# Rescheduling the second half of the modulation-row matmuls over attention steps and PSUM banks

A Trainium2 kernel in raw Bass, reviewed for correctness before it was run.

## The reference

~~~python
import math
import jax, jax.numpy as jnp
from jax import lax
import numpy as np
D_MODEL = 1024
BATCH = 1
SEQ = 128
DEPTH = 2
DEC_BATCH = 1
DEC_SEQ = 512
PAST_LEN = 256
GRID_W = 64
Q_BLOCK = 128
ROPE_THETA = 10000.0
EPS = 1e-6
N_MOD = 6
HEAD_DIM = 64
MIX_W = D_MODEL
MLA_HEADS = 6
MLA_NOPE = 32
MLA_ROPE = 32
MLA_V = 64
KV_RANK = 128
GQA_HEADS = 6
GQA_KV_HEADS = 2
GQA_GROUP = GQA_HEADS // GQA_KV_HEADS
DIFF_HEADS = 4
DIFF_QK = 32
DIFF_V = 64
MLA_W = MLA_HEADS * MLA_V
GQA_W = GQA_HEADS * HEAD_DIM
DIFF_W = DIFF_HEADS * DIFF_V
IN_SIZES = (MLA_HEADS * (MLA_NOPE + MLA_ROPE), KV_RANK, MLA_ROPE,
            GQA_HEADS * HEAD_DIM, GQA_KV_HEADS * HEAD_DIM, GQA_KV_HEADS * HEAD_DIM,
            DIFF_HEADS * 2 * DIFF_QK, DIFF_HEADS * 2 * DIFF_QK, DIFF_HEADS * DIFF_V)
IN_COLS = sum(IN_SIZES)
N_GROUPS = 4
EXPERTS_PER_GROUP = 4
N_EXPERTS = N_GROUPS * EXPERTS_PER_GROUP
TOP_K = 2
D_FF_EXPERT = 256
kernel_name = 'hybrid_diffusion_prefix_trunk_step'
def rms_norm(x, g):
    xf = x.astype(jnp.float32)
    y = xf * lax.rsqrt(jnp.mean(xf * xf, axis=-1, keepdims=True) + EPS)
    return (y * g.astype(jnp.float32)).astype(x.dtype)
def axial_rope(n_tokens, rot_dim):
    rows = n_tokens // GRID_W
    row = jnp.repeat(jnp.arange(rows, dtype=jnp.float32), GRID_W)
    col = jnp.tile(jnp.arange(GRID_W, dtype=jnp.float32), rows)
    quarter = rot_dim // 4
    inv = ROPE_THETA ** (-jnp.arange(quarter, dtype=jnp.float32) / quarter)
    ang = jnp.concatenate([row[:, None] * inv, col[:, None] * inv], axis=-1)
    return jnp.cos(ang), jnp.sin(ang)
def apply_rope(x, cos, sin):
    half = x.shape[-1] // 2
    shape = (cos.shape[0],) + (1,) * (x.ndim - 3) + (half,)
    cos = cos.reshape(shape).astype(x.dtype)
    sin = sin.reshape(shape).astype(x.dtype)
    x1, x2 = x[..., :half], x[..., half:]
    return jnp.concatenate([x1 * cos - x2 * sin, x1 * sin + x2 * cos], axis=-1)
def attend(q, k, v):
    B, Sq, KH, G, dk = q.shape
    dv = v.shape[-1]
    nb = Sq // Q_BLOCK
    scale = dk ** -0.5
    qb = jnp.moveaxis(q.reshape(B, nb, Q_BLOCK, KH, G, dk), 1, 0)
    def one(qblk):
        s = jnp.einsum('bqhgd,bkhd->bhgqk', qblk, k).astype(jnp.float32) * scale
        p = jax.nn.softmax(s, axis=-1)
        return jnp.einsum('bhgqk,bkhe->bqhge', p.astype(v.dtype), v)
    o = lax.map(one, qb)
    return jnp.moveaxis(o, 0, 1).reshape(B, Sq, KH, G, dv)
def split_cols(z):
    out, start = [], 0
    for size in IN_SIZES:
        out.append(z[..., start:start + size])
        start += size
    return out
def token_tensors(h, w_in, kv_g, qn_g, kn_g, rope):
    B, S, _ = h.shape
    z = jnp.einsum('bsd,de->bse', h, w_in)
    pa, pckv, pkr, pqg, pkg, pvg, pqd, pkd, pvd = split_cols(z)
    q_a = pa.reshape(B, S, MLA_HEADS, MLA_NOPE + MLA_ROPE)
    ckv = rms_norm(pckv, kv_g)
    k_rope = pkr
    q_g = rms_norm(pqg.reshape(B, S, GQA_KV_HEADS, GQA_GROUP, HEAD_DIM), qn_g)
    k_g = rms_norm(pkg.reshape(B, S, GQA_KV_HEADS, HEAD_DIM), kn_g)
    v_g = pvg.reshape(B, S, GQA_KV_HEADS, HEAD_DIM)
    q_d = pqd.reshape(B, S, DIFF_HEADS, 2, DIFF_QK)
    k_d = pkd.reshape(B, S, DIFF_HEADS, 2, DIFF_QK)
    v_d = pvd.reshape(B, S, DIFF_HEADS, DIFF_V)
    if rope is not None:
        (c32, s32), (c64, s64) = rope
        q_a = jnp.concatenate([q_a[..., :MLA_NOPE], apply_rope(q_a[..., MLA_NOPE:], c32, s32)], axis=-1)
        k_rope = apply_rope(k_rope, c32, s32)
        q_g = apply_rope(q_g, c64, s64)
        k_g = apply_rope(k_g, c64, s64)
        q_d = apply_rope(q_d, c32, s32)
        k_d = apply_rope(k_d, c32, s32)
    return (q_a, q_g, q_d), (ckv, k_rope, k_g, v_g, k_d, v_d)
def mix(qs, kvs, w_uk, w_uv, lam_p, diff_g, lam_init, w_out):
    q_a, q_g, q_d = qs
    ckv, k_rope, k_g, v_g, k_d, v_d = kvs
    B, S = q_a.shape[:2]
    Sk = ckv.shape[1]
    k_nope = jnp.einsum('bkr,rhd->bkhd', ckv, w_uk)
    v_a = jnp.einsum('bkr,rhe->bkhe', ckv, w_uv)
    k_a = jnp.concatenate([k_nope, jnp.broadcast_to(k_rope[:, :, None, :], (B, Sk, MLA_HEADS, MLA_ROPE))], axis=-1)
    o_a = attend(q_a[:, :, :, None, :], k_a, v_a).reshape(B, S, MLA_W)
    o_g = attend(q_g, k_g, v_g).reshape(B, S, GQA_W)
    lp = lam_p.astype(jnp.float32)
    lam = jnp.exp(jnp.sum(lp[0] * lp[1])) - jnp.exp(jnp.sum(lp[2] * lp[3])) + lam_init
    o1 = attend(q_d[:, :, :, 0:1, :], k_d[:, :, :, 0], v_d)[:, :, :, 0]
    o2 = attend(q_d[:, :, :, 1:2, :], k_d[:, :, :, 1], v_d)[:, :, :, 0]
    o_d = rms_norm(o1.astype(jnp.float32) - lam * o2.astype(jnp.float32), diff_g) * (1.0 - lam_init)
    o_d = o_d.astype(o1.dtype).reshape(B, S, DIFF_W)
    o = jnp.concatenate([o_a, o_g, o_d], axis=-1)
    return jnp.einsum('bse,ed->bsd', o, w_out)
def hier_moe(h, w_grp, b_grp, w_rtr, b_rtr, w_gate, w_up, w_down):
    B, S, D = h.shape
    t = h.reshape(B * S, D)
    T = t.shape[0]
    g_prob = jax.nn.softmax((t @ w_grp + b_grp).astype(jnp.float32), axis=-1)
    g_top, g_idx = lax.top_k(g_prob, 1)
    e_logits = (t @ w_rtr + b_rtr).astype(jnp.float32).reshape(T, N_GROUPS, EXPERTS_PER_GROUP)
    e_sel = jnp.take_along_axis(e_logits, jnp.broadcast_to(g_idx[:, :, None], (T, 1, EXPERTS_PER_GROUP)), axis=1)[:, 0]
    e_top, e_idx = lax.top_k(jax.nn.softmax(e_sel, axis=-1), TOP_K)
    e_top = e_top / jnp.sum(e_top, axis=-1, keepdims=True)
    expert_id = g_idx * EXPERTS_PER_GROUP + e_idx
    weights = g_top * e_top
    gates = jnp.sum(jax.nn.one_hot(expert_id, N_EXPERTS, dtype=jnp.float32) * weights[..., None], axis=1)
    a = jnp.einsum('td,edf->tef', t, w_gate)
    u = jnp.einsum('td,edf->tef', t, w_up)
    hid = jax.nn.silu(a) * u * gates.astype(t.dtype)[..., None]
    y = jnp.einsum('tef,efd->td', hid, w_down)
    return y.reshape(B, S, D)
def block(x, cond, i, rope, ctx_kv, p):
    (norm1_g, norm2_g, w_mod, b_mod, w_in, kv_g, w_uk, w_uv, qn_g, kn_g, diff_lambda, diff_g, w_out,
     w_grp, b_grp, w_rtr, b_rtr, w_gate, w_up, w_down) = p
    mod = (jnp.einsum('bd,de->be', jax.nn.silu(cond), w_mod[i]) + b_mod[i]).reshape(cond.shape[0], N_MOD, D_MODEL)[:, :, None, :]
    shift1, scale1, gate1, shift2, scale2, gate2 = (mod[:, j] for j in range(N_MOD))
    h = rms_norm(x, norm1_g[i]) * (1 + scale1) + shift1
    qs, kv = token_tensors(h, w_in[i], kv_g[i], qn_g[i], kn_g[i], rope)
    if ctx_kv is None:
        kv_read = kv
    else:
        kv_read = tuple(jnp.concatenate([cached, own], axis=1) for cached, own in zip(ctx_kv, kv))
    lam_init = 0.8 - 0.6 * math.exp(-0.3 * i)
    x = x + gate1 * mix(qs, kv_read, w_uk[i], w_uv[i], diff_lambda[i], diff_g[i], lam_init, w_out[i])
    h = rms_norm(x, norm2_g[i]) * (1 + scale2) + shift2
    x = x + gate2 * hier_moe(h, w_grp[i], b_grp[i], w_rtr[i], b_rtr[i], w_gate[i], w_up[i], w_down[i])
    return x, kv
def setup_inputs(seed: int = 0) -> dict:
    key = jax.random.key(seed)
    ks = jax.random.split(key, 32)
    n = lambda k, shape, s=1.0: jax.random.normal(k, shape, jnp.float32) * s
    D = D_MODEL
    return {
        'x_prompt': n(ks[0], (BATCH, SEQ, D)),
        'x_sample': n(ks[1], (DEC_BATCH, DEC_SEQ, D)),
        'c': n(ks[2], (DEC_BATCH, D)),
        'cache_mla_ckv': n(ks[3], (DEC_BATCH, DEPTH, PAST_LEN, KV_RANK)),
        'cache_mla_krope': n(ks[4], (DEC_BATCH, DEPTH, PAST_LEN, MLA_ROPE)),
        'cache_gqa_k': n(ks[5], (DEC_BATCH, DEPTH, PAST_LEN, GQA_KV_HEADS, HEAD_DIM)),
        'cache_gqa_v': n(ks[6], (DEC_BATCH, DEPTH, PAST_LEN, GQA_KV_HEADS, HEAD_DIM)),
        'cache_diff_k': n(ks[7], (DEC_BATCH, DEPTH, PAST_LEN, DIFF_HEADS, 2, DIFF_QK)),
        'cache_diff_v': n(ks[8], (DEC_BATCH, DEPTH, PAST_LEN, DIFF_HEADS, DIFF_V)),
        'c_ctx': n(ks[9], (D,)),
        'norm1_g': 1.0 + n(ks[10], (DEPTH, D), 0.1),
        'norm2_g': 1.0 + n(ks[11], (DEPTH, D), 0.1),
        'w_mod': n(ks[12], (DEPTH, D, N_MOD * D), D ** -0.5),
        'b_mod': n(ks[13], (DEPTH, N_MOD * D), 0.02),
        'w_in': n(ks[14], (DEPTH, D, IN_COLS), D ** -0.5),
        'mla_kv_norm_g': 1.0 + n(ks[15], (DEPTH, KV_RANK), 0.1),
        'mla_w_uk': n(ks[16], (DEPTH, KV_RANK, MLA_HEADS, MLA_NOPE), KV_RANK ** -0.5),
        'mla_w_uv': n(ks[17], (DEPTH, KV_RANK, MLA_HEADS, MLA_V), KV_RANK ** -0.5),
        'gqa_q_norm_g': 1.0 + n(ks[18], (DEPTH, HEAD_DIM), 0.1),
        'gqa_k_norm_g': 1.0 + n(ks[19], (DEPTH, HEAD_DIM), 0.1),
        'diff_lambda': n(ks[20], (DEPTH, 4, DIFF_QK), 0.1),
        'diff_norm_g': 1.0 + n(ks[21], (DEPTH, DIFF_V), 0.1),
        'w_out': n(ks[22], (DEPTH, MIX_W, D), MIX_W ** -0.5),
        'moe_w_group': n(ks[23], (DEPTH, D, N_GROUPS), D ** -0.5),
        'moe_b_group': n(ks[24], (DEPTH, N_GROUPS), 0.01),
        'moe_w_router': n(ks[25], (DEPTH, D, N_EXPERTS), D ** -0.5),
        'moe_b_router': n(ks[26], (DEPTH, N_EXPERTS), 0.01),
        'moe_w_gate': n(ks[27], (DEPTH, N_EXPERTS, D, D_FF_EXPERT), D ** -0.5),
        'moe_w_up': n(ks[28], (DEPTH, N_EXPERTS, D, D_FF_EXPERT), D ** -0.5),
        'moe_w_down': n(ks[29], (DEPTH, N_EXPERTS, D_FF_EXPERT, D), D_FF_EXPERT ** -0.5),
        'final_norm_g': 1.0 + n(ks[30], (D,), 0.1),
    }
def reference(x_prompt, x_sample, c, cache_mla_ckv, cache_mla_krope, cache_gqa_k, cache_gqa_v,
              cache_diff_k, cache_diff_v, c_ctx, norm1_g, norm2_g, w_mod, b_mod, w_in,
              mla_kv_norm_g, mla_w_uk, mla_w_uv, gqa_q_norm_g, gqa_k_norm_g, diff_lambda, diff_norm_g,
              w_out, moe_w_group, moe_b_group, moe_w_router, moe_b_router, moe_w_gate, moe_w_up,
              moe_w_down, final_norm_g):
    p = (norm1_g, norm2_g, w_mod, b_mod, w_in, mla_kv_norm_g, mla_w_uk, mla_w_uv, gqa_q_norm_g,
         gqa_k_norm_g, diff_lambda, diff_norm_g, w_out, moe_w_group, moe_b_group, moe_w_router,
         moe_b_router, moe_w_gate, moe_w_up, moe_w_down)
    x = x_prompt
    ctx_states = []
    for i in range(DEPTH):
        x, kv = block(x, c_ctx[None, :], i, None, None, p)
        ctx_states.append(kv)
    y_prompt = rms_norm(x, final_norm_g)
    new_mla_ckv = jnp.stack([s[0] for s in ctx_states], axis=1)
    new_mla_krope = jnp.stack([s[1] for s in ctx_states], axis=1)
    new_gqa_k = jnp.stack([s[2] for s in ctx_states], axis=1)
    new_gqa_v = jnp.stack([s[3] for s in ctx_states], axis=1)
    new_diff_k = jnp.stack([s[4] for s in ctx_states], axis=1)
    new_diff_v = jnp.stack([s[5] for s in ctx_states], axis=1)
    n_lat = x_sample.shape[1]
    rope = (axial_rope(n_lat, MLA_ROPE), axial_rope(n_lat, HEAD_DIM))
    caches = (cache_mla_ckv, cache_mla_krope, cache_gqa_k, cache_gqa_v, cache_diff_k, cache_diff_v)
    x = x_sample
    for i in range(DEPTH):
        ctx_kv = tuple(cch[:, i] for cch in caches)
        x, _ = block(x, c, i, rope, ctx_kv, p)
    y_sample = rms_norm(x, final_norm_g)
    return (y_prompt, y_sample, new_mla_ckv, new_mla_krope, new_gqa_k, new_gqa_v, new_diff_k, new_diff_v)
_drawn_inputs = setup_inputs
def setup_inputs(seed=0):
    import zlib
    import numpy as np
    out = dict(_drawn_inputs(seed))
    spreads = {}
    factors = {'gqa_q_norm_g': 5.699, 'moe_b_group': 4.474, 'moe_b_router': 3.398}
    for name, (base, spread) in spreads.items():
        noise = np.random.default_rng([zlib.crc32(name.encode()), seed]).standard_normal(out[name].shape)
        drawn = base * np.exp(spread * noise) if base else spread * noise
        out[name] = __import__('jax').numpy.asarray(drawn.astype(out[name].dtype))
    for name, factor in factors.items():
        out[name] = (out[name] * factor).astype(out[name].dtype)
    return out
~~~

## The kernel before

This version passed the check below.

Parts that the change does not touch are left out, as marked.

~~~python
from contextlib import ExitStack, nullcontext
import numpy as np
import concourse.bass as bass
from concourse import mybir
F32 = mybir.dt.float32
I32 = mybir.dt.int32
BF16 = mybir.dt.bfloat16
ALU = mybir.AluOpType
ACT = mybir.ActivationFunctionType
AX = mybir.AxisListType
P = 128
D = 1024
KC = D // P
DEPTH = 2
T_CTX, T_LAT, PAST = 128, 512, 256
NT = (T_CTX + T_LAT) // P
EPS = 1e-6
GRID_W = 64
ROPE_THETA = 10000.0
RANK = 128
HM, HG, GKV, GJ, HD = 6, 6, 2, 3, 4
FF = 256
NE, NGRP, EPG = 16, 4, 4
BLK = [(0, 512), (512, 928), (928, 1440), (1440, 1952)]
N_PAIR = 2 * NT * P
HALF = P // 2
N_ET = ((N_PAIR + NE * HALF) // HALF - 1 + 1) // 2
N_HALF = 2 * N_ET
C_MAX = NT * P // HALF
N_SLOT = N_ET * P
MIN_ET = -(-N_PAIR // P)
EI_RING, EI_ARENA, EI_FORM, EI_LAST, EI_DONE = (N_ET * k for k in range(5))
EI_USED = EI_DONE + NE
N_SMALL_IN = 20
N_SMALL_FIRST = 12
N_SMALL_KEYS = 9
NU = 2 + NT
KCOL = [0, 128, 768, 256, 384, 512, 640]
SEEN = [0, 1, 3, 4, 5, 6]
KEYS = NU * P
N_PR = 10
N_U = 8
MAPS = 2 * N_PR
def pair_of(p):
    if p < 6:
        return p, min(p, 3), (0, 64), 64, 64 ** -0.5
    h = p - 6
    r = 64 * (h % 2)
    return 6 + h // 2, 4 + h // 2, (r, r + 32), 32, 32 ** -0.5
UNIT_OF = {0: 0, 1: 1, 2: 2, 3: 3, 4: 4, 5: 5, 7: 6, 9: 7}
def value_columns(u):
    if u < 3:
        return 128 * u, 128 * u + 64
    if u < 6:
        return 384, 448
    return 512 + 128 * (u - 6), 576 + 128 * (u - 6)
WO_COLS = [(0, 384), (384, 768), (768, 1024)]
RING = 4
N_MOD = 12
MOD_FIRST = 4
MOD_CTX = 4
MOD_LAT = MOD_FIRST + MOD_CTX
def mod_of_step(k):
    if k in range(3, 3 + 2 * MOD_CTX, 2):
        return MOD_FIRST + (k - 3) // 2
    return MOD_LAT + k - 10 if 10 <= k < 10 + N_MOD - MOD_LAT else None
LATE = (3, 2, 0, 1)
def expert_at(q):
    return q % NGRP * EPG + q // NGRP
EVEN_SLOTS = (LATE[0], LATE[2])
def step_tables():
    at = [LATE[x % RING] for x in range(NE)] + [0]
    a, form = [], []
    for x in range(NE):
        odd, even = (x, x + 1) if x % 2 else (x + 1, x)
        a += [at[x], at[odd]]
        form += [2, EVEN_SLOTS.index(LATE[even % RING])]
    out = np.zeros((2, 2, NE), np.float32)
    for k, g in enumerate((a, form)):
        for x in range(NE - 1):
            out[k, 1, x] = g[2 * x + 1] - g[2 * x]
            out[k, 0, x] = g[2 * x + 2] - g[2 * x + 1]
    return out
def ring_uses():
    uses = [("mod", 0, j, j) for j in range(MOD_FIRST)]
    for l in range(DEPTH):
        uses += [("in", l, b, b) for b in range(len(BLK))]
        uses += [("mod", l, j, (j - MOD_FIRST) % 3) for j in range(MOD_FIRST, N_MOD)]
        uses += [("out", l, b, (b + N_MOD - MOD_FIRST) % 3) for b in range(len(WO_COLS))]
        if l + 1 < DEPTH:
            uses += [("mod", l + 1, j, LATE[j]) for j in range(MOD_FIRST)]
        uses += [("moe", l, e, LATE[e]) for e in range(RING)]
    return uses
USES = ring_uses()
USE_AT = {u[:3]: g for g, u in enumerate(USES)}
SLOT_AT = {u[:3]: u[3] for u in USES}
USE_BEFORE = [max((h for h in range(g) if USES[h][3] == u[3]), default=None) for g, u in enumerate(USES)]
USE_CUM = [16 * sum({"moe": 0, "out": 4}.get(v[0], 1) for v in USES[:g + 1] if v[3] == u[3])
           for g, u in enumerate(USES)]
def trunk(nc, a, o):
    def scratch(name, shape, dt=F32):
        return nc.dram_tensor(name, shape, dt).ap()
# ... lines 103 to 106 left out
    with ctx:
        def sb(name, cols, dt=F32):
            return ctx.enter_context(nc.sbuf_tensor(name, [P, cols], dt))
        def sem(name):
            return ctx.enter_context(nc.semaphore(name))
# ... lines 112 to 157 left out
        ps = ctx.enter_context(nc.psum_tensor("ps", [P, 8, 512], F32))
# ... lines 159 to 163 left out
        V = arena[:, V0:V0 + NU * 768].rearrange("p (u n) -> p u n", u=NU)
# ... lines 165 to 210 left out
        hidT = [work[:, 1024 + 256 * s:1024 + 256 * (s + 1)].rearrange("p (c n) -> p c n", c=2)
                for s in range(2)]
        ss1, rs1 = small[:, 0:5], small[:, 5:10]
        ss9, rs9 = small[:, 10:19], small[:, 20:29]
        inv9 = small[:, 30:39]
        lam4 = small[:, 86:90]
        lam = small[:, 90:91]
        neglam = small[:, 91:92]
        ss2, rs2 = small[:, 104:109], small[:, 109:114]
        ssf, rsf = small[:, 114:119], small[:, 119:124]
        fac, negh = small[:, 39:55], small[:, 55:71]
        by_step = lane_w[:, 0:64].rearrange("p (k n) -> p k n", k=2)
        k64 = small[:, 140:150]
        iota_t = lane[:, 0:N_HALF]
        two = lane[:, 0:N_HALF:2]
        k_view = [k_tok[:, 640 * s:640 * (s + 1)] for s in range(2)]
        gate2l = modrow[:, 0:D]
        def hT_bank(t, r):
            return 1 if t == 0 and r == 1 else 7
        def mod_rows_of(j):
            if j < MOD_FIRST:
                r = 32 * (j // 2)
                return [modrow[r:r + 2, 512 * (j % 2) + 256 * h:512 * (j % 2) + 256 * (h + 1)] for h in range(2)]
            r, c = (64, 0)[j // 4 - 1], 256 * (j % 4)
            return [modrow[r + 32 * h:r + 32 * h + 2, c:c + 256] for h in range(2)]
        def mod_quarters(j):
            return [v[:, 128 * h:128 * (h + 1)] for v in mod_rows_of(j) for h in range(2)]
        def mod_colsT(l):
            return ps[:, 6, 384:416] if l == 0 else ps[:, 7, 0:32]
        def mod_bank(j):
            return 2 + j % 2 if j < MOD_FIRST else 1 + 2 * (j % 2) if j < MOD_LAT else 3
        def mod_cols(j):
            return slice(0, 128) if j < MOD_LAT else slice(384, 512)
        mod_c = modcol[:].rearrange("p (j k c) -> p j k c", j=2, k=2)
        silu_v = silu_c[:].rearrange("p (k c) -> p k c", k=2)
        w_landed = [sem(f"w_landed{s}") for s in range(RING)]
        wgu_landed = [sem(f"wgu_landed{e}") for e in range(RING)]
        wd_landed = [sem(f"wd_landed{e}") for e in range(RING)]
        gu_loaded = [sem(f"gu_loaded{l}") for l in range(DEPTH)]
        dn_loaded = [sem(f"dn_loaded{l}") for l in range(DEPTH)]
        s_setup_dma = sem("s_setup_dma")
        s_small = sem("s_small")
        s_vcache = sem("s_vcache")
        s_cond = sem("s_cond")
        s_modbias = sem("s_modbias")
        s_rowout = [sem(f"s_rowout{s}") for s in range(2)]
        s_x0 = sem("s_x0")
        s_rope = sem("s_rope")
        s_first = sem("s_first")
        s_keys = sem("s_keys")
        modT_done = sem("modT_done")
        s_ctxout = sem("s_ctxout")
        s_gate1 = sem("s_gate1")
        s_bcast = sem("s_bcast")
        s_a2 = sem("s_a2")
        s_col2 = sem("s_col2")
        col2_done = sem("col2_done")
        col2_used = sem("col2_used")
        sum2_used = sem("sum2_used")
        part2_ready = sem("part2_ready")
        sum2_done = sem("sum2_done")
        lastT_done = sem("lastT_done")
        last_evac_d = sem("last_evac_d")
# ... lines 274 to 286 left out
        mod_done = sem("mod_done")
        mod_evac = sem("mod_evac")
        a1_ready = sem("a1_ready")
        ss1_ready = sem("ss1_ready")
# ... lines 291 to 360 left out
        NP = NT * N_PR
        NS = 2 * NP
        NUT = NT * N_U
# ... lines 364 to 403 left out
        RT = [0]
# ... lines 405 to 430 left out
        def _(sp):
            for k, src in enumerate((a["c_ctx"], a["c"][0])):
                sp.dma_start(cond[:, k * KC:(k + 1) * KC], src.rearrange("(p c) -> p c", c=KC)).then_inc(s_cond, 16)
            def slot_free(g):
                uk, ul, ui, _ = USES[USE_BEFORE[g]]
                if uk == "mod":
                    sp.wait_ge(mod_done, ul * N_MOD + ui + 1)
                elif uk == "in":
                    sp.wait_ge(z_done, ul * 4 * NT + 4 * (NT - 1) + ui + 1)
                    if ui == 3:
                        sp.wait_ge(pv_done, (ul + 1) * NUT)
                elif uk == "out":
                    sp.wait_ge(wo_done, ul * 15 + 3 * (NT - 1) + ui + 1)
                else:
# ... lines 445 to 467 left out
            for g, (kind, l, i, at) in enumerate(USES):
# ... lines 469 to 490 left out
                if kind == "in" and i < 2 and l >= 1:
                    sp.wait_ge(s_yin[i], l * 32)
                if USE_BEFORE[g] is not None:
                    slot_free(g)
                if kind == "out":
# ... lines 496 to 515 left out
        def _(pool):
# ... lines 517 to 549 left out
            roots = [0]
            def rsqrt(out, v, n, more=None):
                if more is None:
                    pool.tensor_scalar(v, v, EPS, None, ALU.add).then_inc(eps_in, 1)
                else:
                    pool.tensor_scalar(v, v, more, EPS, ALU.add, ALU.add).then_inc(eps_in, 1)
# ... lines 556 to 558 left out
            def mod_store(l, j):
                pool.wait_ge(mod_evac, l * N_MOD + j + 1)
                for h, rows_ in enumerate(mod_rows_of(j)):
                    dma(mod_rows[l, :, j * 512 + 256 * h:j * 512 + 256 * (h + 1)], rows_, accum_op=ALU.add
# ... lines 563 to 617 left out
            for l in range(DEPTH):
# ... lines 619 to 635 left out
                def factors(t):
# ... lines 637 to 642 left out
                    pool.tensor_tensor(fac[:, 12:16], msv[:], rec1[:], ALU.mult).then_inc(fac_ready, 1)
                for j in range(MOD_FIRST, N_MOD):
                    mod_store(l, j)
                for k in range(2):
# ... lines 647 to 693 left out
                for i in range(N_ET):
                    if i == 2:
                        load_tiles_used(pool, l)
                    with if_used(pool, i):
# ... lines 698 to 701 left out
                        pool.indirect_dma_start(
                            out=hg[i % 2], out_offset=None, in_=h_rows,
                            in_offset=bass.IndirectOffsetOnAxis(ap=idx[:, i:i + 1], axis=0)
                        ).then_inc(s_hg[l][i % 2], 16)
# ... lines 706 to 720 left out
                for t in range(NT):
                    for k in range(2):
                        pool.indirect_dma_start(
                            out=y_in[t][k], out_offset=None, in_=y_rows,
                            in_offset=bass.IndirectOffsetOnAxis(ap=slots_i[:, k * NT + t:k * NT + t + 1], axis=0)
                        ).then_inc(s_yin[t], 16)
# ... lines 727 to 736 left out
        def _(act):
            act.wait_ge(s_cond, 32)
            act.activation(cond_e[:], cond[:], ACT.Exp, scale=-1.0).then_inc(c_e, 1)
            def mod_copy(l, j):
                act.wait_ge(mod_done, l * N_MOD + j + 1)
                if l >= 1 and j < 8:
                    act.wait_ge(s_rowout[1 if j < MOD_FIRST else 0], 128 * l)
                for h, rows_ in enumerate(mod_quarters(j)):
                    last = act.activation(rows_, ps[32 * h:32 * h + 2, mod_bank(j), mod_cols(j)], ACT.Copy)
                last.then_inc(mod_evac, 1)
            def norm1_sums(l, t):
                if l >= 1:
                    act.wait_ge(x_ready, (l - 1) * NT + t + 1)
                elif t == 0:
                    act.wait_ge(s_x0, 16)
                else:
# ... lines 753 to 771 left out
            for u in range(2):
                key_copies_a(0, u)
                key_copies_b(0, u)
            for j in range(1, MOD_FIRST):
                mod_copy(0, j)
            def final_sums(t):
# ... lines 778 to 784 left out
            for l in range(DEPTH):
# ... lines 786 to 831 left out
                def probs(k, m):
                    t, p = divmod(k, N_PR)
                    n = 2 * k + m
                    act.wait_ge(m_ready, l * NS + n + 1)
# ... lines 836 to 902 left out
                if l + 1 < DEPTH:
                    for j in range(MOD_FIRST):
                        mod_copy(l + 1, j)
                def rows_in(i):
# ... lines 907 to 944 left out
        def _(dve):
            tt, ts, stt, cp = dve.tensor_tensor, dve.tensor_scalar, dve.scalar_tensor_tensor, dve.tensor_copy
            red = dve.tensor_reduce
            dve.wait_ge(c_e, 1)
            ts(cond_e[:], cond_e[:], 1.0, None, ALU.add)
            dve.drain()
            dve.reciprocal(cond_e[:], cond_e[:])
# ... lines 952 to 970 left out
            for l in range(DEPTH):
# ... lines 972 to 981 left out
                def norm_x(t):
                    dve.wait_ge(rs1_ready, l * NT + t + 1)
                    ts(xn[t % 2], x_t[t], rs1[:, t:t + 1], None, ALU.mult).then_inc(xn_ready, 1)
                def hT_copy(t):
                    dve.wait_ge(hT_done, l * 2 * NT + 2 * t + 1)
# ... lines 987 to 991 left out
                def rotate(t, src, H, w, outs):
# ... lines 993 to 995 left out
                    C = rope_c[:, 0:n].rearrange("p (h k w) -> p h k w", h=H, k=2)
                    S = rope_s[:, 0:n].rearrange("p (h k w) -> p h k w", h=H, k=2)
# ... lines 998 to 1006 left out
                def z_block(t, b):
# ... lines 1008 to 1011 left out
                    if b == 0:
# ... lines 1013 to 1023 left out
                        dve.drain()
                    elif b == 1:
                        rotate(t, z[:, 0:32].unsqueeze(1), 1, 16,
                               [kt[:, 160:192].unsqueeze(1), kt[:, 224:256].unsqueeze(1)])
# ... lines 1028 to 1041 left out
                        rotate(t, q3, HG, 32, [q3])
                    elif b == 2:
                        kv = z[:, 0:128]
                        cp(junk[:, 0:128], kv)
# ... lines 1046 to 1058 left out
                    else:
                        rotate(t, z[:, 0:256].rearrange("p (h n) -> p h n", h=8), 8, 16,
                               [kt[:, 384:640].rearrange("p (h n) -> p h n", h=8)]).then_inc(z_used_d, 1)
                        dve.wait_ge(rs9_ready, l * NT + t + 1)
                        ts(kt[:, 0:128], kt[:, 0:128], rs9[:, 0:1], None, ALU.mult)
                        q3 = q_tok[t][:, 384:768].rearrange("p (h n) -> p h n", h=HG)
                        tt(q3, q3, rs9[:, 1:7].unsqueeze(2).to_broadcast([P, HG, 64]), ALU.mult)
# ... lines 1066 to 1100 left out
                tt(lam, lam4[:, 2:3], lam4[:, 3:4], ALU.subtract)
                ts(df_col[:], df_col[:], lconst[:, 1:2], None, ALU.mult)
                dve.drain()
                ts(neglam, lam, lconst[:, 0:1], -1.0, ALU.add, ALU.mult)
# ... lines 1105 to 1108 left out
                def row_max(k, m):
                    t, p = divmod(k, N_PR)
                    dve.wait_ge(s_done, l * NS + 2 * k + m + 1)
                    col = negm[:, 2 * (k % 3) + m:2 * (k % 3) + m + 1]
                    if t == 0:
                        i_, o_ = ps[:, 2 * m, 0:P], pr[k % 3][m][:, 0:P]
                    else:
                        i_ = ps[:, 2 * m:2 * m + 2, 0:384]
                        o_ = pr[k % 3][m].rearrange("p (a n) -> p a n", a=2)
                    ts(o_, i_, -pair_of(p)[4], None, ALU.mult, ALU.min, accum_out=col).then_inc(m_ready, 1)
                def mod_copy(j):
                    dve.wait_ge(mod_done, l * N_MOD + j + 1)
                    for h, rows_ in enumerate(mod_quarters(j)):
                        last = cp(rows_, ps[32 * h:32 * h + 2, mod_bank(j), mod_cols(j)])
                    last.then_inc(mod_evac, 1)
                def probsT(k):
                    t, p = divmod(k, N_PR)
                    u = UNIT_OF[p]
                    dve.wait_ge(pt_done[1], units_before(l, t, u, 1) + 1)
                    dve.wait_ge(pv_done, l * NUT + t * N_U + u - 1)
                    cp(prT[u % 2][:, 512:1024], ps[:, 5, :]).then_inc(pt_evac[1], 1)
                def difference(k):
                    t, p = divmod(k, N_PR)
                    n = P if t == 0 else 768
                    c = MAPS * (t % 2) + 2 * p
# ... lines 1134 to 1140 left out
                    if p in (6, 8):
                        to = dbuf if t else dctx
                        if p == 8:
                            dve.wait_ge(pt_done[min(t, 1)], units_before(l, t, 6, min(t, 1)) + 1)
                        elif t >= 2:
                            dve.wait_ge(pt_done[1], units_before(l, t - 1, 7, 1) + 1)
                        elif t == 1:
                            for j in range(2):
                                dve.wait_ge(s_rowout[j], 128 * (l + 1))
# ... lines 1150 to 1195 left out
                for k in range(NP + 1):
                    t, p = divmod(k, N_PR)
                    if k < NP:
                        row_max(k, 0)
                        row_max(k, 1)
                    if t == NT - 1:
# ... lines 1202 to 1207 left out
                        if p == 4:
                            mixer_bias()
                    if k >= N_PR and mod_of_step(k) is not None:
                        mod_copy(mod_of_step(k))
                    if k - 2 >= N_PR and (k - 2) % N_PR in UNIT_OF:
                        probsT(k - 2)
                    if k >= 1 and (k - 1) % N_PR >= 6:
                        difference(k - 1)
                    if p == 0 and t >= 2:
# ... lines 1217 to 1254 left out
                def last_copy(n):
                    c0, c1, at = ((0, 3, 4), None, (6, 8, 7))[n]
                    dve.wait_ge(lastT_done, 3 * l + n + 1)
                    dve.wait_ge(rt_done, l * NT + NT - 1)
# ... lines 1259 to 1285 left out
                G, E = logits[:, :, 0:4], logits[:, :, 4:20]
# ... lines 1287 to 1338 left out
                tt(r_excl, r_incl, r_nt, ALU.subtract)
                ts(r_par, r_incl[:, 0:NE:2], 0.5, None, ALU.mult)
                dve.drain()
                halves = lane[:, 0:N_ET + 1]
# ... lines 1343 to 1358 left out
                tt(a4, a4, par2, ALU.mult)
                ts(r_excl, r_excl, float(HALF), None, ALU.mult)
                dve.drain()
                tt(r_excl[:, 1:NE:2], r_excl[:, 1:NE:2], r_par, ALU.subtract)
# ... lines 1363 to 1376 left out
                dve.drain()
                ts(r_lane, slots_i[:], P - 1, None, ALU.bitwise_and)
                ts(r_tile, slots_i[:], P.bit_length() - 1, None, ALU.arith_shift_right)
                dve.drain()
                tt(tile_hot, by_tile(r_tile), tiles, ALU.is_equal)
                dve.drain()
                ts(pair_ids[:, :, 0, :], tile_hot, tok_id[:, 0:1], None, ALU.mult)
                for k in range(2):
                    one = slice(k * NT, (k + 1) * NT)
                    tt(pair_ids[:, one, 1, :], tile_hot[:, one, :],
                       lane[:, 0:NT].unsqueeze(2).to_broadcast([P, NT, N_ET]), ALU.mult)
# ... lines 1388 to 1390 left out
                b6 = r_big[0:1, :].rearrange("p (i e) -> p i e", e=NE)
                row = slice(0, 1)
                tt(b6, r_incl[row, :].unsqueeze(1).to_broadcast([1, N_HALF, NE]),
                   iota_t[row, :].unsqueeze(2).to_broadcast([1, N_HALF, NE]), ALU.is_le)
# ... lines 1395 to 1417 left out
                ts(experts_i[row, EI_ARENA:EI_ARENA + N_ET], a_, 2048.0, DN0 + 2048.0 * LATE[0], ALU.mult, ALU.add)
                ts(experts_i[row, EI_FORM:EI_FORM + N_ET], r_steps[row, N_ET:2 * N_ET], 2.0, None, ALU.add
                   ).then_inc(experts_ready, 1)
                dve.wait_ge(r_exp, 2 * l + 2)
                red(r_gtop, v3(r_gex, 4), AX.X, ALU.add)
                ts(r_den, r_ex2, 1.0, None, ALU.add)
                dve.drain()
                tt(r_den, r_den, r_gtop, ALU.mult)
# ... lines 1426 to 1435 left out
                def hidden(i):
                    with if_used(dve, i):
                        G_ = ps[:, 2 + i % 2, :]
                        dve.wait_ge(sig_done[l], i + 1)
                        ts(sig[i % 2], sig[i % 2], 1.0, None, ALU.add)
                        dve.drain()
                        dve.reciprocal(sig[i % 2], sig[i % 2])
# ... lines 1443 to 1461 left out
                rows_in(0)
                for i in range(N_ET + 1):
                    if i >= 1:
                        hiddenT(i - 1)
                    if i + 1 < N_ET:
                        rows_in(i + 1)
                    if i < N_ET:
                        hidden(i)
                    if i >= 1:
                        y_copy(i - 1)
                for t in range(1 if l + 1 < DEPTH else NT):
                    add_experts(l, t)
                    if l == DEPTH - 1 and t >= 2:
                        final_scale(t - 2)
            for t in (NT - 2, NT - 1):
                final_scale(t)
        @block.tensor
        def _(pe):
            mm = pe.matmul
            def tr(out, in_):
                return pe.transpose(out, in_, ident[:])
            pe.sem_inc(k2_done, 1)
            pe.sem_inc(hT_evac, 1)
            pe.sem_inc(kA_evac, 1)
            pe.sem_inc(kB_evac, 1)
            pe.wait_ge(c_cond, 1)
            pe.wait_ge(c_const, 1)
            def mod_chunk(l, j):
                g = USE_AT["mod", l, j]
                pe.wait_ge(w_landed[USES[g][3]], USE_CUM[g])
                if j >= MOD_LAT:
                    pe.wait_ge(mod_evac, l * N_MOD + j)
                elif l * N_MOD + j >= 2:
                    pe.wait_ge(mod_evac, l * N_MOD + j - 1)
                w = slot[USES[g][3]].rearrange("p (c n) -> p c n", c=KC)
                for c in range(KC):
                    for h in range(4):
                        last = mm(ps[32 * h:32 * h + 2, mod_bank(j), mod_cols(j)], silu_v[:, :, c],
                                  w[:, c, 128 * h:128 * (h + 1)], start=(c == 0), stop=(c == KC - 1))
                last.then_inc(mod_done, 1)
            def mod_T(l):
                pe.wait_ge(mod_evac, l * N_MOD + MOD_FIRST)
                if l >= 1:
                    pe.wait_ge(last_evac_d, 2 * l)
                for j in range(2):
                    if j == 1:
                        pe.wait_ge(modT_done, 2 * l + 1)
                    for c in range(KC):
                        at = 2 * (KC * j + c)
                        last = pe.transpose(mod_colsT(l)[:, at:at + 2], modrow[32 * j:32 * j + 2, c:D:KC],
                                            ident[32 * j:32 * j + 2, 32 * j:32 * j + 2])
                    last.then_inc(modT_done, 1)
            def keys1(l, u):
                kt = k_view[u % 2]
                if u < 2:
                    pe.wait_ge(s_keys, (l + 1) * (16 * (N_SMALL_KEYS - 2)))
                else:
                    pe.wait_ge(k_ready, l * NT + u - 1)
                pe.wait_ge(kA_evac, l * NU + u + 1)
                tr(ps[:, 4, 0:128], kt[:, 0:128])
                tr(ps[:, 4, 128:256], kt[:, 256:384])
                tr(ps[:, 4, 256:384], kt[:, 384:512])
                tr(ps[:, 4, 384:512], kt[:, 512:640]).then_inc(k1_done, 1)
            def keys2(l, u):
# ... lines 1526 to 1531 left out
                mm(ps[:, 6, 0:384], ckvT[:], wuv[:], start=True, stop=True).then_inc(k2_done, 1)
            mod_chunk(0, 0)
            for u in range(2):
                keys1(0, u)
                keys2(0, u)
            for j in range(1, MOD_FIRST):
                mod_chunk(0, j)
            mod_T(0)
            for l in range(DEPTH):
# ... lines 1541 to 1553 left out
                def z_block(t, b):
                    if t == 0:
                        w_slots["in", b] = landed("in", b)
                        if b == 0:
                            pe.wait_ge(mod_evac, l * N_MOD + MOD_FIRST)
                        pe.wait_ge(hT_evac, l * 2 * NT + 3)
                    else:
# ... lines 1561 to 1589 left out
                        hT_round(t + 1, 1)
                    z_block(t, 3)
                keys1(l, NU - 1)
                keys2(l, NU - 1)
                def queries_T(t):
                    pe.wait_ge(k_ready, l * NT + t + 1)
                    pe.wait_ge(z_used_a, l * 3 * NT + 3 * t + 3)
                    for r in range(2):
                        for b in range(4):
                            last = tr(ps[:, 4 + r, b * P:(b + 1) * P],
                                      q_tok[t][:, (4 * r + b) * P:(4 * r + b + 1) * P])
                        last.then_inc(qt_done, 1)
                def scores(k):
                    t, p = divmod(k, N_PR)
                    block_, plane, rows, n, _ = pair_of(p)
                    if p == 0:
                        pe.wait_ge(qt_evac_d, l * NT + t + 1)
                        pe.wait_ge(qt_evac_a, l * NT + t + 1)
                    if k >= 1:
                        pe.wait_ge(m_ready, l * NS + 2 * k)
                    if t == NT - 1 and p == 1:
                        pe.wait_ge(s_col2, (l + 1) * 32)
                        pe.transpose(cols2T, col2rows, ident[0:4 * KC, 0:4 * KC]).then_inc(col2_done, 1)
                    if t == NT - 1 and p == 2:
                        pe.wait_ge(col2_used, l + 1)
                    if t == NT - 1 and p == 4:
                        pe.wait_ge(part2_ready, l + 1)
                        mm(sum2, ones[:], part2, start=True, stop=True).then_inc(sum2_done, 1)
                    if t == NT - 1 and p == 5:
                        pe.wait_ge(sum2_used, l + 1)
                    if k == N_PR + N_MOD - MOD_LAT:
                        pe.wait_ge(mod_evac, (l + 1) * N_MOD)
                    elif k >= N_PR and mod_of_step(k) is not None:
                        mod_chunk(l, mod_of_step(k))
                    q = qT[:, (t % 2) * D + block_ * P:(t % 2) * D + (block_ + 1) * P]
                    if t == 0:
                        for m, r in enumerate(rows):
                            mm(ps[:, 2 * m, 0:P], q[r:r + n, :], kT[r:r + n, plane, 768:896],
                               start=True, stop=True).then_inc(s_done, 1)
                        return
                    for c in range(2):
                        for m, r in enumerate(rows):
                            last = mm(ps[:, 2 * m + c, 0:384], q[r:r + n, :],
                                      kT[r:r + n, plane, 384 * c:384 * (c + 1)], start=True, stop=True)
                            if c == 1:
                                last.then_inc(s_done, 1)
                def probsT(k):
                    t, p = divmod(k, N_PR)
                    u = UNIT_OF[p]
                    if p < 6:
                        pe.wait_ge(exp_done, l * NS + 2 * k + 2)
                        ab = pr[k % 3]
                    else:
                        pe.wait_ge(d_ready, l * 4 * NT + 4 * t + p - 5)
                        ab = [dbuf if t else dctx, pr[k % 3][0]]
                    pe.wait_ge(pt_evac[0], units_before(l, t, u, 0))
                    if t == 0:
                        if p == 7:
                            pe.wait_ge(qt_evac_d, l * NT + 2)
                        for m in range(2):
                            last = tr(ps[:, 4, m * P:(m + 1) * P], ab[m][:, 0:P])
                        last.then_inc(pt_done[0], 1)
                        return
# ... lines 1653 to 1665 left out
                def values(k):
                    t, p = divmod(k, N_PR)
                    u = UNIT_OF[p]
                    w = prT[u % 2]
# ... lines 1670 to 1681 left out
                                      V[:, s_, vc:vc + 64], w[:, 768 * m + c * P:768 * m + (c + 1) * P],
                                      start=(c == 0), stop=(c == len(seen) - 1))
                    last.then_inc(pv_done, 1)
                def square_sums(t):
                    pe.wait_ge(sq_ready, l * NT + t + 1)
                    pe.wait_ge(pt_evac[2], units_before(l, t + 1, 6, 2) if t + 1 < NT else (l + 1) * (NUT - N_U))
                    for c in range(2):
                        last = mm(ps[:, 6, 2 * c:2 * c + 2], sq[:, c * P:(c + 1) * P], sel64[:],
                                  start=True, stop=True)
                    last.then_inc(ms_done, 1)
                def factors_T(t):
                    pe.wait_ge(fac_ready, l * NT + t + 1)
                    for r in range(2):
                        for q in range(4):
                            u = 4 * r + q
                            for m in range(2):
                                last = mm(ps[64 * m:64 * (m + 1), 4 + r, q * P:(q + 1) * P],
                                          fac[:, 2 * u + m:2 * u + m + 1].to_broadcast([P, 64]), ident[:],
                                          start=True, stop=True)
                        last.then_inc(r_done, 1)
                pe.wait_ge(kA_evac, (l + 1) * NU + 1)
                pe.wait_ge(kB_evac, (l + 1) * NU + 1)
                pe.wait_ge(z_used_d, (l + 1) * (4 * NT))
                pe.wait_ge(z_used_a, (l + 1) * (3 * NT))
                pe.wait_ge(hT_evac, (l + 1) * (2 * NT) + 1)
                queries_T(0)
                for k in range(NP + 3):
                    t, p = divmod(k, N_PR)
                    if k < NP:
                        scores(k)
                    if 2 <= k < NP + 2 and (k - 2) % N_PR in UNIT_OF:
                        probsT(k - 2)
                    if k >= 3 and (k - 3) % N_PR in UNIT_OF:
                        values(k - 3)
                    if k < N_PR and mod_of_step(k) is not None:
                        mod_chunk(l, mod_of_step(k))
                    if p == 0 and t >= 2:
                        pe.wait_ge(pt_evac[0], units_before(l, t - 1, 7, 0))
                        pe.wait_ge(pt_evac[1], units_before(l, t - 1, 7, 1))
                        factors_T(t - 2)
                    if p == 8:
                        if t + 1 < NT:
                            pe.wait_ge(pt_evac[0], units_before(l, t, 6, 0))
                            if t >= 1:
                                pe.wait_ge(pt_evac[1], units_before(l, t, 6, 1))
                            queries_T(t + 1)
                        if t >= 1:
                            square_sums(t - 1)
                def out_block(t, b):
                    n = 3 * t + b
                    if t == 0:
                        w_slots["out", b] = landed("out", b)
                    if n >= 4:
                        pe.wait_ge(xo_done, l * 15 + n - 3)
                    else:
                        pe.wait_ge(m_ready, (l + 1) * NS)
                    pe.wait_ge(oT_ready, l * NT + t + 1)
                    w_ = WO_COLS[b][1] - WO_COLS[b][0]
                    w = w_slots["out", b][:, 0:KC * w_].rearrange("p (c n) -> p c n", c=KC)
                    for c in range(KC):
                        last = mm(ps[:, n % 4, 0:w_], oT[:, c, t * P:(t + 1) * P], w[:, c, :],
# ... lines 1743 to 1795 left out
                if l + 1 < DEPTH:
                    mod_chunk(l + 1, 0)
                    mod_chunk(l + 1, 1)
                pe.wait_ge(r_mask, l + 1)
                pe.wait_ge(lg_ready, l * NT + NT)
# ... lines 1801 to 1807 left out
                if l + 1 < DEPTH:
                    mod_chunk(l + 1, 2)
                    mod_chunk(l + 1, 3)
                    mod_T(l + 1)
                pe.wait_ge(r_hot, l + 1)
# ... lines 1813 to 1832 left out
                def gate_up(i):
                    with if_used(pe, i):
# ... lines 1835 to 1837 left out
                        if i >= 2:
                            pe.wait_ge(hid_ready[l], i - 1)
                        elif l + 1 < DEPTH:
                            pe.wait_ge(mod_evac, (l + 1) * N_MOD + MOD_FIRST)
                        wa = ring[:, bass.ds(at_ring[i], 4096)].rearrange("p (k c n) -> p c k n", k=2, c=KC)
                        g = ps[:, 2 + i % 2, :].rearrange("p (k n) -> p k n", k=2)
# ... lines 1844 to 1869 left out
                def down(i):
                    with if_used(pe, i):
# ... lines 1872 to 1878 left out
                        def of_two(b):
                            wb = arena[:, DN0 + 2048 * b:DN0 + 2048 * (b + 1)].rearrange("p (c n) -> p c n", c=2)
                            for k in range(2):
                                y = ps[:, 5 + k, :]
                                for c in range(2):
                                    cols = slice(k * 512, (k + 1) * 512)
                                    mm(y[0:HALF, :], h[:, c, 0:HALF], wa[:, c, cols], start=(c == 0), stop=(c == 1))
                                    last = mm(y[HALF:P, :], h[:, c, HALF:P], wb[:, c, cols],
# ... lines 1887 to 1915 left out
_INS = ['x_prompt', 'x_sample', 'c', 'cache_mla_ckv', 'cache_mla_krope', 'cache_gqa_k', 'cache_gqa_v',
# ... lines 1917 to 1920 left out
_OUTS = [('y_prompt', (1, T_CTX, D)), ('y_sample', (1, T_LAT, D)),
# ... lines 1922 to 1924 left out
def _rope_table():
# ... lines 1926 to 1930 left out
    for rot, c0 in ((32, 0), (64, 32)):
        quarter = rot // 4
        inv = (np.float32(ROPE_THETA) ** (-np.arange(quarter, dtype=np.float32) / np.float32(quarter))).astype(np.float32)
        ang = np.concatenate([row[:, None] * inv, col[:, None] * inv], axis=-1)
        tab[T_CTX:, c0:c0 + rot // 2] = np.cos(ang)
        tab[T_CTX:, c0 + rot // 2:c0 + rot] = np.sin(ang)
# ... lines 1937 to 1943 left out
def kernel(**inputs):
# ... lines 1945 to 1955 left out
    for name, v in given.items():
        arrays[f"in_{name}"] = v
        a[name] = nc.dram_tensor(f"in_{name}", v.shape, mybir.dt.from_np(v.dtype), kind="ExternalInput").ap()
    for name, shape in _OUTS:
        o[name] = nc.dram_tensor(f"out_{name}", shape, F32, kind="ExternalOutput").ap()
# ... lines 1961 to 1964 left out
~~~

## The change

The modulation chunks 8 to 11 used to run at steps 10 to 13, all in the spare columns of bank 3, so each had to wait for the previous one's evacuation and held back that step's scores. The change places chunks 8 and 9 in banks 5 and 6, which are idle until the first transposes of the second token tile, and issues them behind the scores of steps 10 and 11. Chunks 10 and 11 stay in bank 3 at steps 13 and 14. One wait at step 12 returns banks 5 and 6 to the probability transposes.

~~~diff
--- before.py
+++ after.py
@@ -59,12 +59,13 @@
 N_MOD = 12
 MOD_FIRST = 4
 MOD_CTX = 4
 MOD_LAT = MOD_FIRST + MOD_CTX
+MOD_STEPS = (10, 11, 13, 14)
 def mod_of_step(k):
     if k in range(3, 3 + 2 * MOD_CTX, 2):
         return MOD_FIRST + (k - 3) // 2
-    return MOD_LAT + k - 10 if 10 <= k < 10 + N_MOD - MOD_LAT else None
+    return MOD_LAT + MOD_STEPS.index(k) if k in MOD_STEPS else None
 LATE = (3, 2, 0, 1)
 def expert_at(q):
     return q % NGRP * EPG + q // NGRP
 EVEN_SLOTS = (LATE[0], LATE[2])
@@ -237,11 +238,13 @@
             return [v[:, 128 * h:128 * (h + 1)] for v in mod_rows_of(j) for h in range(2)]
         def mod_colsT(l):
             return ps[:, 6, 384:416] if l == 0 else ps[:, 7, 0:32]
         def mod_bank(j):
-            return 2 + j % 2 if j < MOD_FIRST else 1 + 2 * (j % 2) if j < MOD_LAT else 3
+            if j >= MOD_LAT:
+                return (5, 6, 3, 3)[j - MOD_LAT]
+            return 2 + j % 2 if j < MOD_FIRST else 1 + 2 * (j % 2)
         def mod_cols(j):
-            return slice(0, 128) if j < MOD_LAT else slice(384, 512)
+            return slice(0, 128) if j < MOD_LAT + 2 else slice(384, 512)
         mod_c = modcol[:].rearrange("p (j k c) -> p j k c", j=2, k=2)
         silu_v = silu_c[:].rearrange("p (k c) -> p k c", k=2)
         w_landed = [sem(f"w_landed{s}") for s in range(RING)]
         wgu_landed = [sem(f"wgu_landed{e}") for e in range(RING)]
@@ -1488,11 +1491,11 @@
             pe.wait_ge(c_const, 1)
             def mod_chunk(l, j):
                 g = USE_AT["mod", l, j]
                 pe.wait_ge(w_landed[USES[g][3]], USE_CUM[g])
-                if j >= MOD_LAT:
+                if j in (MOD_LAT, N_MOD - 1):
                     pe.wait_ge(mod_evac, l * N_MOD + j)
-                elif l * N_MOD + j >= 2:
+                elif j < MOD_LAT and l * N_MOD + j >= 2:
                     pe.wait_ge(mod_evac, l * N_MOD + j - 1)
                 w = slot[USES[g][3]].rearrange("p (c n) -> p c n", c=KC)
                 for c in range(KC):
                     for h in range(4):
@@ -1616,11 +1619,11 @@
                         pe.wait_ge(part2_ready, l + 1)
                         mm(sum2, ones[:], part2, start=True, stop=True).then_inc(sum2_done, 1)
                     if t == NT - 1 and p == 5:
                         pe.wait_ge(sum2_used, l + 1)
-                    if k == N_PR + N_MOD - MOD_LAT:
+                    if k == MOD_STEPS[-1] + 1:
                         pe.wait_ge(mod_evac, (l + 1) * N_MOD)
-                    elif k >= N_PR and mod_of_step(k) is not None:
+                    elif k in MOD_STEPS[2:]:
                         mod_chunk(l, mod_of_step(k))
                     q = qT[:, (t % 2) * D + block_ * P:(t % 2) * D + (block_ + 1) * P]
                     if t == 0:
                         for m, r in enumerate(rows):
@@ -1708,8 +1711,12 @@
                 for k in range(NP + 3):
                     t, p = divmod(k, N_PR)
                     if k < NP:
                         scores(k)
+                    if k in MOD_STEPS[:2]:
+                        mod_chunk(l, mod_of_step(k))
+                    if k == N_PR + 2:
+                        pe.wait_ge(mod_evac, l * N_MOD + MOD_LAT + 2)
                     if 2 <= k < NP + 2 and (k - 2) % N_PR in UNIT_OF:
                         probsT(k - 2)
                     if k >= 3 and (k - 3) % N_PR in UNIT_OF:
                         values(k - 3)
~~~

## The check

The check is the build for the chip, then a run in the instruction-level simulator with its race detector on. The run must end, and the outputs must be finite and agree with the reference within bounds. The ways it can end:

A. it passes
B. a data race: two accesses to the same memory (SBUF, PSUM or DRAM) that nothing orders, a PSUM bank conflict among them
C. a semaphore race: a wait that different increments can meet, or an increment or clear that is not ordered with a wait and can change what the wait sees
D. deadlock or hang: instructions wait on each other for ever, whether the build finds the cycle, the simulator stops, or the run times out
E. NaN or inf turns up in an output or on the way
F. wrong values: finite, but they differ from the reference by more than the check allows
G. a read of memory that was never written or still holds another tile's data, or an access out of bounds
H. the build refuses the kernel: no space, an operand or instruction that the hardware rules do not allow, or a check of the builder such as low-precision accumulation
I. the chip stops the program with an error

## The review, before the run

**Steps and counts.** `mod_of_step` now gives chunks 8, 9, 10 and 11 at k = 10, 11, 13 and 14. PE and the Vector engine both use it, so `mod_done` and `mod_evac` still rise once per chunk, in order, 12 per layer. The ring slots (1, 2, 0, 1) and their load order are unchanged.

**Bank 5, chunk 8.** Its last user is `queries_T(1)` at k = 8. `scores(10)` has p == 0 and waits for `qt_evac_d` and `qt_evac_a` at `l * NT + 2`, so the bank is empty. The next writer is `probsT(10)` at k = 12, behind `pe.wait_ge(mod_evac, l * N_MOD + MOD_LAT + 2)`. Safe.

**Bank 6, chunk 9.** The keys' values were evacuated before the loop (`kB_evac`). At t == 0 `probsT` writes only bank 4, and `square_sums(0)` comes at k = 18. The same step-12 wait protects the reuse. Safe, taking the left-out `values` output to be in bank 7.

**Bank 3, chunks 10 and 11.** Chunk 10 follows `m_ready` for step 12. Chunk 11 waits for `l * N_MOD + 11`, which is chunk 10's copy. Step 15 waits for `(l + 1) * N_MOD` before its scores. Safe.

**Deadlock.** The Vector engine copies chunk 8 after `row_max(10)`, and PE issues that chunk after `scores(10)`. The step-12 wait needs the copy at the engine's step 11, which needs `scores(11)`, chunk 9 and the engine's earlier steps. No cycle.

**Semaphore order.** ScalarE copies chunks up to 7 and the Vector engine copies 8 to 11. Chunk 8 still waits for `l * N_MOD + 8`, so the two engines' increments of `mod_evac` cannot mix.

**Modrow reuse.** `difference` for t == 1 waits for both `s_rowout` at k = 17, after the copy at step 14. Safe.

**Least trusted: `scores(10)` against the copies of chunks 6 and 7.** `mod_bank` puts chunk 6 in bank 1 and chunk 7 in bank 3, both in columns 0:128. These banks are free at t == 0, where scores use only banks 0 and 2. At k = 10 the scores become `mm(ps[:, 2 * m + c, 0:384], ...)`, which covers banks 0 to 3 and overwrites both chunks.

Before the change, `mod_chunk(l, 8)` ran inside `scores(10)` ahead of those matmuls. Its `pe.wait_ge(mod_evac, l * N_MOD + 8)` therefore also guarded them. The call now stands after `scores(k)`, so the same wait comes after the overwrite.

The waits left in front of the matmuls are these:
- `qt_evac_d` and `qt_evac_a` at `l * NT + 2`, for queries transposed at k = 8.
- `m_ready >= l * NS + 20`, which is `row_max(9)` on the Vector engine, whose own wait is only for `scores(9)`.

PE issues chunk 7 at the end of k = 9, after `probsT(7)`. Chunk 7's own wait is `l * N_MOD + 6`, which covers chunks 0 to 5 only. Nothing PE waits for afterwards follows from ScalarE's copy of chunk 7, unless ScalarE evacuates the queries after that copy.

That loop is left out, but the order is unlikely. The queries are ready from k = 8, and the later tiles need bank 5 back before `probsT` of p == 7. PE also issues chunk 7 only behind that step's transposes. So ScalarE may still be reading `ps[32 * h:32 * h + 2, 3, 0:128]` while PE writes `ps[:, 3, 0:384]`: the same bytes and the same bank. The Trainium skill's page "PSUM — Partial Sum Buffer" says the hardware does not arbitrate such a pair. Chunk 6 has two more steps of slack and is probably covered by `qt_evac_a`.

**Numerics and shapes.** The chunks keep their 2 x 128 pieces at partitions 0, 32, 64 and 96, and each group starts with `start=(c == 0)`. No change.

Chances: A 18, B 73, C 2, D 3, E 1, F 1, G 1, H 1, I 0.

Forecast: B

## The result

The version failed with a data race.

~~~text
PsumBankConflict: PSUM bank conflict (core 0): Activation READ(ps) and the earlier PE WRITE(ps) both use PSUM bank 3, partitions 0-31, and nothing orders them: the earlier instruction is PE instruction #615 and engine Activation is only synchronized with PE instructions through #611. Two engines may not access one 2048-byte PSUM bank within the same 32-partition quadrant at the same time, reads included and whether or not their bytes overlap (here partitions 0-127 on PE and 0-1 on Activation): the bank is one single-ported RAM per partition and the hardware does not arbitrate. On trn2 the NEFF runs to completion and NRT reports TRAINIUM_NC_ERROR_TYPE_PSUM_COLLISION (NRT_EXEC_COMPLETED_WITH_ERR, code 1004), a colliding read can return corrupted data and a colliding Activation or DVE write is mostly dropped; measured for every pairing of a PE write, an Activation read or write and a DVE read or write in one block, clean across quadrants and across banks. Order the two with a semaphore wait, or put them on different banks. (neuron-cc's scheduler fences such pairs, in a pass concourse does not run; Tile serializes the accesses to each PSUM bank.)
Prior Instruction I-8006 :  PE Matmult out=[dt.float32@ps_set+1536:[[4096, 128], [1, 384]]] in=[dt.float32@arena_set+1016192:[[15872, 64], [1, 384]], dt.float32@qT_set+132096:[[2048, 64], [1, 128]]] start_tensor_calc=True stop_tensor_calc=True tile_size=(64, 128) tile_position=(64, 0)  update:S[s_done]++1
Current Instruction I-2114 : ACT Activation wait:S[mod_done]>=8 out=[dt.float32@modrow_set+66304:[[1024, 2], [1, 128]]] in=[dt.float32@ps_set+1536:[[4096, 2], [1, 128]], 0, 1, 0] func=ActivationFunctionType.Copy 
~~~

## The repair

A later version passed the same check. Against the failing version:

~~~diff
--- before.py
+++ after.py
@@ -1486,19 +1486,19 @@
             pe.sem_inc(k2_done, 1)
             pe.sem_inc(hT_evac, 1)
             pe.sem_inc(kA_evac, 1)
             pe.sem_inc(kB_evac, 1)
             pe.wait_ge(c_cond, 1)
             pe.wait_ge(c_const, 1)
             def mod_chunk(l, j):
                 g = USE_AT["mod", l, j]
                 pe.wait_ge(w_landed[USES[g][3]], USE_CUM[g])
-                if j in (MOD_LAT, N_MOD - 1):
+                if j == N_MOD - 1:
                     pe.wait_ge(mod_evac, l * N_MOD + j)
                 elif j < MOD_LAT and l * N_MOD + j >= 2:
                     pe.wait_ge(mod_evac, l * N_MOD + j - 1)
                 w = slot[USES[g][3]].rearrange("p (c n) -> p c n", c=KC)
                 for c in range(KC):
                     for h in range(4):
                         last = mm(ps[32 * h:32 * h + 2, mod_bank(j), mod_cols(j)], silu_v[:, :, c],
                                   w[:, c, 128 * h:128 * (h + 1)], start=(c == 0), stop=(c == KC - 1))
                 last.then_inc(mod_done, 1)
@@ -1614,18 +1614,20 @@
                         pe.wait_ge(s_col2, (l + 1) * 32)
                         pe.transpose(cols2T, col2rows, ident[0:4 * KC, 0:4 * KC]).then_inc(col2_done, 1)
                     if t == NT - 1 and p == 2:
                         pe.wait_ge(col2_used, l + 1)
                     if t == NT - 1 and p == 4:
                         pe.wait_ge(part2_ready, l + 1)
                         mm(sum2, ones[:], part2, start=True, stop=True).then_inc(sum2_done, 1)
                     if t == NT - 1 and p == 5:
                         pe.wait_ge(sum2_used, l + 1)
+                    if k == N_PR:
+                        pe.wait_ge(mod_evac, l * N_MOD + MOD_LAT)
                     if k == MOD_STEPS[-1] + 1:
                         pe.wait_ge(mod_evac, (l + 1) * N_MOD)
                     elif k in MOD_STEPS[2:]:
                         mod_chunk(l, mod_of_step(k))
                     q = qT[:, (t % 2) * D + block_ * P:(t % 2) * D + (block_ + 1) * P]
                     if t == 0:
                         for m, r in enumerate(rows):
                             mm(ps[:, 2 * m, 0:P], q[r:r + n, :], kT[r:r + n, plane, 768:896],
                                start=True, stop=True).then_inc(s_done, 1)
~~~

## Which parts matter

Each of these was run through the same check:

- only the part of the repair at lines 1495 to 1495 (from `if j in (MOD_LAT, N_MOD - 1):`) of the failing version: failed with a data race, as before
- only the part of the repair at lines 1623 to 1623 (from `if k == MOD_STEPS[-1] + 1:`) of the failing version: passed the check

## Why

**The fault.** The change moved the call of `mod_chunk(l, 8)` without seeing that its wait also protected the scores. Before the change, `scores(10)` reached `mod_chunk(l, mod_of_step(k))` ahead of its own matmuls. There `pe.wait_ge(mod_evac, l * N_MOD + j)` with j = 8 held PE until chunks 0 to 7 had been copied out. After the change, `elif k in MOD_STEPS[2:]:` no longer catches step 10. The chunk is issued by `if k in MOD_STEPS[:2]:`, which stands after `scores(k)`.

**Why the scores need that wait.** `mod_bank` puts chunk 7 in bank `1 + 2 * (7 % 2)` = 3, columns 0:128. While t == 0 the scores write only banks 0 and 2. From t == 1 they write `ps[:, 2 * m + c, 0:384]`, so banks 0 to 3, starting at k = 10. PE issues chunk 7 at the end of step 9, immediately before `scores(10)`. The waits left in front are `qt_evac_d` and `qt_evac_a` (queries transposed at step 8) and `m_ready` at `l * NS + 20`, which `row_max(9)` meets. As the report shows, none of them implies that ScalarE has copied chunk 7.

**Reading the message.** Offset 1536 of `ps` is 3 × 512, so bank 3. The ScalarE instruction waits for `mod_done` >= 8, which is `l * N_MOD + j + 1` for l = 0, j = 7. It reads partitions 0 and 1, the first quarter of that chunk.

In the matmul, the `qT` offset 132096 minus 64 rows of 2048 leaves 1024, which is `(t % 2) * D + block_ * P` with t odd and block 0, so p = 0. The `arena` offset 1016192 minus 64 rows of 15872 leaves 384, so c = 1 if `kT`, whose definition is left out, starts at column 0; rows from 64 mean m = 1, and 2 * m + c = 3 agrees with both. Of the steps with p = 0 and t odd, k = 30 and all of layer 1 come after step 15's wait for all 12 copies. So this is the fourth matmul of `scores(10)` in layer 0.

The gap from #611 to #615 fits. If waits take no number, #611 is the last matmul of chunk 7, to which `mod_done` synchronizes ScalarE, and the four score matmuls are #612 to #615. The message calls the PE write the earlier access, so in the simulator's order the scores were written before ScalarE read the chunk.

**The repair.** The line that matters is `pe.wait_ge(mod_evac, l * N_MOD + MOD_LAT)` under `if k == N_PR:`, ahead of the matmuls of `scores(10)`. Alone it passed the check. It restores the old order: `mod_copy` increments `mod_evac` on its last quarter, so 8 means chunk 7 has been read in full. This is a cure, because the read now happens before the overwrite in both layers. It does not block in a circle: the version before the change held PE at the same count ahead of the same matmuls and passed, and with the new wait the run ended too.

The other part, `if j == N_MOD - 1:` in place of `if j in (MOD_LAT, N_MOD - 1):`, only removes the wait of chunk 8 after the scores. Alone it failed with a data race, as before. With the new wait in place, the removed one is redundant, since PE has already passed the same count at the same step.

**Not settled.** ScalarE's loop is left out, so the printed code does not say whether chunk 6 in bank 1 was exposed as well; the new wait covers it either way. The run stopped at the first report, so the same gap in layer 1 and the resulting values were not observed.

## On a chip

Yes, it can do harm: a score matmul may overwrite the same columns of bank 3 before ScalarE has copied chunk 7, so the modulation rows would receive scores. If the two accesses overlap in time, the Trainium skill's page "PSUM — Partial Sum Buffer" says the hardware does not arbitrate, the run ends with status 1004 and colliding reads mostly get wrong data. Whether the timing on a chip would bring the two together was not run.

## The review in hindsight

The review was right, in cause and in letter. The deciding step was to ask what else the moved wait had guarded: "The call now stands after `scores(k)`, so the same wait comes after the overwrite." It then listed every wait left in front of the score matmuls and argued that none was likely to follow from the copy of chunk 7; for `qt_evac_a` it could not show this, because ScalarE's loop is left out. The bank, the chunk, the step and the two engines it named all agree with the report.

Two points stayed weaker. Chunk 6 was called "probably covered by `qt_evac_a`", which rests on a ScalarE loop that is left out. And "ScalarE may still be reading" describes an overlap; the report has the write first, so the copy could also find the scores already there.

## What to carry to other kernels

When a call that contains a wait is moved later, list every access between the old place and the new one and ask which of them relied on that wait. A wait also holds back later instructions of the same engine, not only the one it was written for. Look hardest where the footprint grows with the trip: here the scores use two PSUM banks in the first tile and four from the second. If a wait guards two users, put it in front of the earlier one.
